# A change to a kernel

A Trainium2 kernel in Tile for eight cores. Each change is traced through the code before it is run; then its result is given, and at the end why.

## The inputs

From the reference program:

~~~python
D_MODEL = 2048
BATCH = 1
SEQ = 512
DEPTH = 2
N_MIXERS = 2
N_A_LAYERS = (DEPTH + 1) // 2
N_B_LAYERS = DEPTH // 2
EPS = 1e-6
EXPAND = 2
CHUNK = 128
A_WIDTH = EXPAND * D_MODEL
A_GROUPS = 16
A_GROUP_DIM = A_WIDTH // A_GROUPS
B_HEAD_DIM = 128
B_HEADS = D_MODEL // B_HEAD_DIM
B_WIDTH = B_HEADS * B_HEAD_DIM
Q_BLOCK = 128
FORGET_BIAS_MEAN = 3.0
kernel_name = "hybrid_gmlp_fox_interleaved"
_drawn_inputs = setup_float32
def setup_float32(seed: int = 0) -> dict:
    key = jax.random.key(0)
    ks = jax.random.split(key, 13)
    f32 = jnp.float32
    x = jax.random.normal(ks[0], (BATCH, SEQ, D_MODEL), f32)
    a_norm_g = 1.0 + 0.05 * jax.random.normal(ks[1], (N_A_LAYERS, D_MODEL), f32)
    a_w_in = jax.random.normal(ks[2], (N_A_LAYERS, D_MODEL, 3 * A_WIDTH), f32) * D_MODEL ** -0.5
    a_v_norm_g = 1.0 + 0.05 * jax.random.normal(ks[3], (N_A_LAYERS, A_WIDTH), f32)
    a_w_s = jax.random.normal(ks[4], (N_A_LAYERS, A_GROUPS, CHUNK, CHUNK), f32) * CHUNK ** -0.5
    a_b_s = 1.0 + 0.1 * jax.random.normal(ks[5], (N_A_LAYERS, A_GROUPS, CHUNK), f32)
    a_w_out = jax.random.normal(ks[6], (N_A_LAYERS, A_WIDTH, D_MODEL), f32) * A_WIDTH ** -0.5
    b_norm_g = 1.0 + 0.05 * jax.random.normal(ks[7], (N_B_LAYERS, D_MODEL), f32)
    b_w_in = jax.random.normal(ks[8], (N_B_LAYERS, D_MODEL, 4 * B_WIDTH + B_HEADS), f32) * D_MODEL ** -0.5
    b_f_bias = FORGET_BIAS_MEAN + 0.5 * jax.random.normal(ks[9], (N_B_LAYERS, B_HEADS), f32)
    b_q_norm_g = 1.0 + 0.05 * jax.random.normal(ks[10], (N_B_LAYERS, B_HEAD_DIM), f32)
    b_k_norm_g = 1.0 + 0.05 * jax.random.normal(ks[11], (N_B_LAYERS, B_HEAD_DIM), f32)
    b_w_out = jax.random.normal(ks[12], (N_B_LAYERS, B_WIDTH, D_MODEL), f32) * B_WIDTH ** -0.5
    return {"x": x, "a_norm_g": a_norm_g, "a_w_in": a_w_in, "a_v_norm_g": a_v_norm_g,
            "a_w_s": a_w_s, "a_b_s": a_b_s, "a_w_out": a_w_out,
            "b_norm_g": b_norm_g, "b_w_in": b_w_in, "b_f_bias": b_f_bias,
            "b_q_norm_g": b_q_norm_g, "b_k_norm_g": b_k_norm_g, "b_w_out": b_w_out}
def setup_float32(seed=0):
    import zlib
    import numpy as np
    out = dict(_drawn_inputs(seed))
    spreads = {}
    factors = {'a_v_norm_g': 4.413, 'b_norm_g': 3.763, 'b_q_norm_g': 7.548, 'b_k_norm_g': 8.0}
    for name, (base, spread) in spreads.items():
        noise = np.random.default_rng([zlib.crc32(name.encode()), seed]).standard_normal(out[name].shape)
        drawn = base * np.exp(spread * noise) if base else spread * noise
        out[name] = __import__('jax').numpy.asarray(drawn.astype(out[name].dtype))
    for name, factor in factors.items():
        out[name] = (out[name] * factor).astype(out[name].dtype)
    return out
def setup_inputs():
    return {k: jnp.asarray(v).astype(jnp.bfloat16) for k, v in setup_float32(0).items()}
~~~

## The kernel

This version passes the check below.

~~~python
from concourse import mybir
import concourse.bass as bass
AF = mybir.ActivationFunctionType
ALU = mybir.AluOpType
AX = mybir.AxisListType
I32 = mybir.dt.int32
F32, F16, BF = mybir.dt.float32, mybir.dt.float16, mybir.dt.bfloat16
ALL = [list(range(8))]
D, T, NC, EPS = 2048, 512, 4, 1e-6
def input_shard_spec():
    S = ("core_a", "core_b", "hbm")
    return {
        "a_v_norm_g": (None, S),
        "a_w_s": (None, S, None, None),
        "a_b_s": (None, S, None),
        "a_w_out": (None, None, S),
        "b_norm_g": (None, S),
        "b_f_bias": (None, S),
        "b_w_out": (None, None, S),
    }
def kernel(tc, ins, outs):
    nc = tc.nc
    out = outs[0]
    V, A, G, PE, SP = nc.vector, nc.scalar, nc.gpsimd, nc.tensor, nc.sync
    with (
        tc.sbuf_pool(name="cst", bufs=1) as cst,
        tc.sbuf_pool(name="wts", bufs=1) as wts,
        tc.sbuf_pool(name="act", bufs=1) as act,
        tc.sbuf_pool(name="tmp", bufs=2) as tmp,
        tc.sbuf_pool(name="ovv", bufs=1) as ovv,
        tc.sbuf_pool(name="ovz", bufs=1) as ovz,
        tc.sbuf_pool(name="ovu", bufs=1) as ovu,
        tc.sbuf_pool(name="ovh", bufs=1) as ovh,
        tc.sbuf_pool(name="ovx", bufs=1) as ovx,
        tc.psum_pool(name="ps", bufs=1) as ps,
    ):
        def psum(tag, shape, dt, bufs):
            return ps.tile(shape, dt, name=tag, tag=tag, bufs=bufs)
        def mm_t(n=512):
            return psum("mm", [128, n], F32, 3)
        def tp_t(n, dt):
            return psum("tp", [128, n, 128], dt, 2)
        xin = ins["x"][0].rearrange("(c p) d -> c p d", p=128)
        xc = [ovx.tile([128, D], BF, name=f"x{c}", offset=c * 4160) for c in range(2)]
        wA = {
            "v": ovv.tile([128, 16, 512], BF, name="w_v", offset=0),
            "z": ovz.tile([128, 16, 512], BF, name="w_z", offset=0),
            "u": ovu.tile([128, 16, 512], BF, name="w_u", offset=0),
        }
        off = {"u": 0, "v": 4096, "z": 8192}
        wain = ins["a_w_in"][0].rearrange("(k p) n -> p k n", p=128)
        wo = wts.tile([128, 32, 256], BF, name="wo")
        woin = ins["a_w_out"][0].rearrange("(k p) n -> p k n", p=128)
        wB = wts.tile([128, 16, 1026], BF, name="wB")
        wbin = ins["b_w_in"][0].rearrange("(k p) n -> p k n", p=128)
        xres = act.tile([128, NC, 256], BF, name="xres")
        def small(name, shape, src):
            t = cst.tile(shape, BF, name=name)
            SP.dma_start(out=t[:], in_=src)
            return t
        SP.dma_start(out=xc[0][:, 0:1024], in_=xin[0][:, 0:1024])
        g16 = small("g16", [16, 128], ins["a_norm_g"][0].rearrange("(k p) -> k p", p=128))
        SP.dma_start(out=xc[0][:, 1024:2048], in_=xin[0][:, 1024:2048])
        SP.dma_start(out=xc[1][:], in_=xin[1])
        pid = SP.partition_id()
        xrin = ins["x"][0].rearrange("(c p) d -> p c d", p=128)
        def load_wA(n, k0, k1):
            return SP.dma_start(out=wA[n][:, k0:k1, :], in_=wain[:, k0:k1, bass.ds(pid * 512 + off[n], 512)])
        def load_wB(i, k0, k1):
            return SP.dma_start(out=wB[:, k0:k1, i * 256:(i + 1) * 256],
                                in_=wbin[:, k0:k1, bass.ds(pid * 256 + i * 2048, 256)])
        load_wA("v", 0, 2)
        SP.dma_start(out=xres[:, 2:4, :], in_=xrin[:, 2:4, bass.ds(pid * 256, 256)])
        g2 = small("g2", [2, 128], ins["a_norm_g"][0].rearrange("(k p) -> k p", p=128)[bass.ds(pid * 2, 2), :])
        load_wA("v", 2, 4)
        load_wA("v", 4, 8)
        load_wA("v", 8, 12)
        load_wA("v", 12, 16)
        gv = small("gv", [128, 512], ins["a_v_norm_g"][0].partition_broadcast(128))
        ws = small("ws", [128, 2, 128], ins["a_w_s"][0].rearrange("g t s -> t g s"))
        bs2 = small("bs2", [2, 128], ins["a_b_s"][0])
        gq = small("gq", [128, 128], ins["b_q_norm_g"][0].partition_broadcast(128))
        gk = small("gk", [128, 128], ins["b_k_norm_g"][0].partition_broadcast(128))
        gB = small("gB", [128, 256], ins["b_norm_g"][0].partition_broadcast(128))
        fb = small("fb", [128, 2], ins["b_f_bias"][0].partition_broadcast(128))
        later = [lambda n=n, k=k: load_wA(n, k, k + 8) for n in "zu" for k in (0, 8)]
        later += [lambda: SP.dma_start(out=xres[:, 0:2, :], in_=xrin[:, 0:2, bass.ds(pid * 256, 256)])]
        for i in range(4):
            later.append(lambda i=i: SP.dma_start(out=wo[:, i * 8:(i + 1) * 8, :], in_=woin[:, i * 8:(i + 1) * 8, :]))
        later.append(lambda: SP.dma_start(out=wB[:, :, 1024:1026], in_=wbin[:, :, bass.ds(pid * 2 + 8192, 2)]))
        for i in (3, 0, 1, 2):
            for k in (0, 8):
                later.append(lambda i=i, k=k: load_wB(i, k, k + 8))
        dep = mybir.DependencyInfo(mybir.DependencyClass.Sync, mybir.DependencyReason.DATA)
        def pump(after):
            if later:
                tc.add_manual_dep(later.pop(0)().ins, after.ins.name, dep, reason="pace")
        onesb = cst.tile([128, 128], BF, name="onesb")
        V.memset(onesb[:], 1.0)
        onesf = cst.tile([128, 128], F32, name="onesf")
        V.memset(onesf[:], 1.0)
        wrm = cst.tile([128, 512], BF, name="wrm")
        V.memset(wrm[:], 0.0)
        idb = cst.tile([128, 128], BF, name="idb")
        G.affine_select(out=idb[:], in_=onesb[:], compare_op=ALU.is_equal, fill=0.0, base=0,
                        pattern=[[-1, 128]], channel_multiplier=1)
        dmy = cst.tile([128, 1], F32, name="dmy")
        A.activation(dmy[:], onesf[:, 0:1], AF.Gelu_apprx_tanh)
        idh = cst.tile([128, 128], F16, name="idh")
        triu = cst.tile([128, 128], F32, name="triu")
        G.affine_select(out=triu[:], in_=onesf[:], compare_op=ALU.is_ge, fill=0.0, base=0,
                        pattern=[[1, 128]], channel_multiplier=-1)
        zerob = cst.tile([128, 128], BF, name="zerob")
        V.memset(zerob[:], 0.0)
        mneg = cst.tile([128, 128], BF, name="mneg")
        G.affine_select(out=mneg[:], in_=zerob[:], compare_op=ALU.is_ge, fill=-1e30, base=0,
                        pattern=[[-1, 128]], channel_multiplier=1)
        nhalf = cst.tile([128, 4], F32, name="nhalf")
        V.memset(nhalf[:], -0.5)
        selc = cst.tile([128, 2], F32, name="selc")
        sel = [cst.tile([128, 128], BF, name=f"sel{h}") for h in range(2)]
        parts = cst.tile([128, NC, 128], BF, name="parts")
        G.memset(parts[:], 0.0)
        def rsqrt(dst, src, n):
            G.tensor_tensor(dst, src, nhalf[:, 0:n], ALU.pow)
        def rsqrt_v(dst, src, n):
            y = tmp.tile([128, 4], F32, name="rs_y")
            a = tmp.tile([128, 4], F32, name="rs_a")
            y, a = y[:, 0:n], a[:, 0:n]
            V.tensor_scalar(a.bitcast(I32), src.bitcast(I32), 1, None, ALU.logical_shift_right)
            V.tensor_scalar(y.bitcast(I32), a.bitcast(I32), -1.0, float(0x5F3759DF), ALU.mult, ALU.add)
            for it in range(2):
                o = dst if it == 1 else y
                V.scalar_tensor_tensor(a, y, -0.5, y, ALU.mult, ALU.mult)
                V.tensor_tensor(a, a, src, ALU.mult)
                V.scalar_tensor_tensor(o, a, 1.5, y, ALU.add, ALU.mult)
        def rsqrt256(dst, src):
            y = tmp.tile([128, 1], F32, name="rc_y")
            a = tmp.tile([128, 1], F32, name="rc_a")
            V.tensor_scalar(a[:].bitcast(I32), src.bitcast(I32), 1, None, ALU.logical_shift_right)
            V.tensor_scalar(y[:].bitcast(I32), a[:].bitcast(I32), -1.0, float(0x5F3759DF), ALU.mult, ALU.add)
            V.scalar_tensor_tensor(a[:], y[:], src, y[:], ALU.mult, ALU.mult)
            V.scalar_tensor_tensor(y[:], a[:], -3.0, y[:], ALU.add, ALU.mult)
            V.scalar_tensor_tensor(a[:], y[:], src, y[:], ALU.mult, ALU.mult)
            V.scalar_tensor_tensor(dst, a[:], -12.0, y[:], ALU.add, ALU.mult)
        with tc.manual_schedule(engines={mybir.EngineType.PE, mybir.EngineType.SP}):
            wps = mm_t()
            for _ in range(5):
                PE.matmul(wps[:], wrm[:, 0:128], wrm[:], start=True, stop=True)
            gp = psum("sm", [128, 16], BF, 1)
            PE.transpose(gp[:], g16[:], idb[0:16, 0:16])
            gA = cst.tile([128, 16], F32, name="gA")
            V.tensor_copy(gA[:], gp[:])
            hT = ovh.tile([128, 16, 256], F16, name="hT", offset=0)
            hx = ovh.tile([128, 8, 258], F32, name="hx", offset=8192)
            hs = act.tile([128, 258], F32, name="hs")
            g2p = psum("s", [128, 2], BF, 2)
            gO = cst.tile([128, 2], F32, name="gO")
            def hk(c, k):
                if c < 2:
                    return hT[:, k, c * 128:(c + 1) * 128]
                r, j = divmod(k, 2)
                return hx[:, r, j * 128 + (c - 2) * 64:j * 128 + (c - 1) * 64].bitcast(F16)
            rstd = act.tile([128, NC], F32, name="rstd")
            hr = act.tile([128, NC], F32, name="hr")
            ssx = act.tile([128, NC], F32, name="ssx")
            evac = {}
            order = mybir.DependencyInfo(mybir.DependencyClass.NoSync, mybir.DependencyReason.DATA)
            def after_evac(ins):
                tc.add_manual_dep(ins.ins, evac["last"].ins.name, order, reason="order")
            def XT(c, j):
                t = tp_t(8, BF)
                for k in range(8):
                    PE.transpose(t[:, k, :], xc[c][:, (j * 8 + k) * 128:(j * 8 + k + 1) * 128], idb[:])
                evac["last"] = V.tensor_tensor(hT[:, j * 8:(j + 1) * 8, c * 128:(c + 1) * 128], t[:],
                                               gA[:, j * 8:(j + 1) * 8].unsqueeze(2).to_broadcast([128, 8, 128]),
                                               ALU.mult)
            def XS(c):
                sq = tmp.tile([128, D], BF, name="junk", tag="junk", bufs=1)
                A.activation(sq[:], xc[c][:], AF.Square, accum_out=ssx[:, c:c + 1])
                ms = tmp.tile([128, 1], F32, name="msx")
                after_evac(V.tensor_scalar(ms[:], ssx[:, c:c + 1], 1.0 / D, EPS, ALU.mult, ALU.add))
                rsqrt(rstd[:, c:c + 1], ms[:], 1)
                V.tensor_scalar(hr[:, c:c + 1], rstd[:, c:c + 1], 0.5, None, ALU.mult)
            def consts():
                after_evac(V.tensor_copy(idh[:], idb[:]))
                for h in range(2):
                    after_evac(V.tensor_reduce(selc[:, h:h + 1], idb[:, 0:6].rearrange("p (a b) -> p b a", b=2)[:, h],
                                               AX.X, ALU.add))
                    V.tensor_scalar(sel[h][:], onesf[:], selc[:, h:h + 1], None, ALU.mult)
            def mmA(n, *cs, mid=None, pace=()):
                p = [mm_t() for _ in cs]
                for k in range(16):
                    if mid and k in mid:
                        mid[k]()
                    for i, c in enumerate(cs):
                        m = PE.matmul(p[i][:], hk(c, k), wA[n][:, k, :],
                                      start=(k == 0), stop=(k == 15))
                    if k in pace:
                        pump(m)
                return p
            v16 = act.tile([128, NC, 512], F16, name="v16")
            ssv = act.tile([128, NC], F32, name="ssv")
            def Vst(c, p):
                vg = tmp.tile([128, 512], F32, name="vg", tag="ga", bufs=3)
                A.activation(vg[:], p[:], AF.Gelu_apprx_tanh, scale=rstd[:, c:c + 1])
                sq = tmp.tile([128, 512], BF, name="junk", tag="junk", bufs=1)
                A.activation(sq[:], vg[:], AF.Square, accum_out=ssv[:, c:c + 1])
                V.tensor_tensor(v16[:, c, :], vg[:], gv[:], ALU.mult)
            def bcast(dst, src, pat, stream):
                with tc.collective(replica_groups=ALL, shared_outs=[dst], sems=1, stream=stream) as cc:
                    (recv,) = cc.sems
                    inc = cc.remote_dma_broadcast_einops(dst, src, remote_sem=recv, repeat=pat)
                    cc.wait_inc(recv, inc, acquire=[dst])
            def XO():
                PE.transpose(g2p[:], g2[:], idb[0:2, 0:2])
                t = psum("s", [128, 2, 2, 128], BF, 2)
                for j in range(2):
                    for c in range(2):
                        PE.transpose(t[:, j, c, :], xres[:, c + 2, j * 128:(j + 1) * 128], idb[:])
                after_evac(V.tensor_copy(gO[:], g2p[:]))
                for j in range(2):
                    evac["last"] = V.tensor_scalar(hs[:, j * 128:(j + 1) * 128].bitcast(F16), t[:, j].rearrange("p c t -> p (c t)"),
                                    gO[:, j:j + 1], None, ALU.mult)
                for c in range(2):
                    sq = tmp.tile([128, 256], BF, name="junk", tag="junk", bufs=1)
                    A.activation(sq[:], xres[:, c + 2, :], AF.Square, accum_out=hs[:, 256 + c:257 + c])
                bcast(hx[:], hs[:], "R p f -> S p R f", "h")
            def XS2():
                ms = tmp.tile([128, 2], F32, name="msx2")
                V.tensor_reduce(ms[:], hx[:, :, 256:258].rearrange("p r o -> p o r"), AX.X, ALU.add)
                V.tensor_scalar(ms[:], ms[:], 1.0 / D, EPS, ALU.mult, ALU.add)
                rsqrt(rstd[:, 2:4], ms[:], 2)
                V.tensor_scalar(hr[:, 2:4], rstd[:, 2:4], 0.5, None, ALU.mult)
            XT(0, 0)
            for _ in range(2):
                PE.matmul(wps[:], wrm[:, 0:128], wrm[:], start=True, stop=True)
            XT(0, 1)
            p0, p1 = mm_t(), mm_t()
            def v_mm(p, c, *ks):
                for k in ks:
                    m = PE.matmul(p[:], hk(c, k), wA["v"][:, k, :], start=(k == 0), stop=(k == 15))
                return m
            XT(1, 0)
            v_mm(p0, 0, 0, 1)
            XT(1, 1)
            v_mm(p0, 0, 2, 3)
            XO()
            v_mm(p1, 1, 0, 1, 2, 3)
            XS(0)
            XS(1)
            consts()
            v_mm(p0, 0, 4, 5, 6, 7)
            for k in range(8, 16):
                v_mm(p1, 1, k - 4)
                m = v_mm(p0, 0, k)
                if k in (9, 12, 15):
                    pump(m)
            v_mm(p1, 1, 12, 13, 14, 15)
            XS2()
            Vst(0, p0)
            Vst(1, p1)
            Vst(2, mmA("v", 2, pace=(4, 12))[0])
            Vst(3, mmA("v", 3, pace=(3, 11))[0])
            wp = tp_t(2, BF)
            for g in range(2):
                PE.transpose(wp[:, g, :], ws[:, g, :], idb[:])
            wT = cst.tile([128, 2, 128], F16, name="wT")
            V.tensor_tensor(wT[:], wp[:], triu[:].unsqueeze(1).to_broadcast([128, 2, 128]), ALU.mult)
            bp = psum("sm", [128, 2], BF, 1)
            PE.transpose(bp[:], bs2[:], idb[0:2, 0:2])
            bcol = cst.tile([128, 2], F32, name="bcol")
            V.tensor_copy(bcol[:], bp[:])
            ssvall = act.tile([128, 8, NC], F32, name="ssvall")
            bcast(ssvall[:], ssv[:], "R p f -> S p R f", "v")
            sv = act.tile([128, NC], F32, name="sv")
            V.tensor_reduce(sv[:], ssvall[:].rearrange("p r c -> p c r"), AX.X, ALU.add)
            V.tensor_scalar(sv[:], sv[:], 1.0 / 4096, EPS, ALU.mult, ALU.add)
            rv = act.tile([128, NC], F32, name="rv")
            rsqrt_v(rv[:], sv[:], NC)
            wS = act.tile([128, NC, 256], F16, name="wS")
            for c in range(NC):
                V.tensor_scalar(wS[:, c, :], wT[:].rearrange("p a b -> p (a b)"), rv[:, c:c + 1], None, ALU.mult)
            zz = {}
            uz = {}
            yA = {}
            yall = {}
            def Zst(c):
                p = mmA("z", c, pace=(3, 11))[0]
                th = tmp.tile([128, 512], F32, name="th", tag="ga", bufs=3)
                A.activation(th[:], p[:], AF.Tanh, scale=hr[:, c:c + 1])
                zz[c] = tmp.tile([128, 512], F32, name="zz", bufs=4)
                V.scalar_tensor_tensor(zz[c][:], th[:], 1.0, p[:], ALU.add, ALU.mult)
            def Ust(c, mid=None):
                p = mmA("u", c, mid=mid, pace=(3, 11))[0]
                ug = tmp.tile([128, 512], F32, name="ug", tag="ga", bufs=3)
                A.activation(ug[:], p[:], AF.Gelu_apprx_tanh, scale=rstd[:, c:c + 1])
                uz[c] = tmp.tile([128, 512], F32, name="uz")
                V.scalar_tensor_tensor(uz[c][:], zz[c][:], hr[:, c:c + 1], ug[:], ALU.mult, ALU.mult)
            def Mst(c):
                p = mm_t()
                for g in range(2):
                    PE.matmul(p[:, g * 256:(g + 1) * 256], wS[:, c, g * 128:(g + 1) * 128],
                              v16[:, c, g * 256:(g + 1) * 256], start=True, stop=True)
                yA[c] = tmp.tile([128, 512], F16, name="yA")
                for g in range(2):
                    s = slice(g * 256, (g + 1) * 256)
                    V.scalar_tensor_tensor(yA[c][:, s], p[:, s], bcol[:, g:g + 1], uz[c][:, s], ALU.add, ALU.mult)
            def Tst(c):
                t = tp_t(4, F16)
                for j in range(4):
                    PE.transpose(t[:, j, :], yA[c][:, j * 128:(j + 1) * 128], idh[:])
                yT = tmp.tile([128, 4, 128], F16, name="yT")
                V.tensor_copy(yT[:], t[:])
                yall[c] = (ovz if c > 1 else ovv).tile([128, 8, 512], F16, name=f"yall{c}", offset=(c % 2) * 8192)
                bcast(yall[c][:], yT[:].rearrange("p a b -> p (a b)"), "R p f -> S p R f", f"y{c}")
            x1 = act.tile([128, NC, 256], F32, name="x1")
            x1p = {}
            x1g = {}
            xs = {}
            xall = {}
            po = {}
            def Omm(c, k0, k1):
                if k0 == 0:
                    po[c] = mm_t(256)
                p = po[c]
                for k in range(k0, k1):
                    r, j = divmod(k, 4)
                    PE.matmul(p[:], yall[c][:, r, j * 128:(j + 1) * 128], wo[:, k, :], start=(k == 0), stop=(k == 31))
            def Ost(c, k0=0):
                Omm(c, k0, 32)
                p = po[c]
                V.tensor_tensor(x1[:, c, :], p[:], xres[:, c, :], ALU.add)
                x1g[c] = tmp.tile([128, 256], F16, name="x1g")
                V.tensor_tensor(x1g[c][:], x1[:, c, :], gB[:], ALU.mult)
                xs[c] = tmp.tile([128, 130], F32, name="xs")
                V.memset(xs[c][:, 129:130], 0.0)
                sq = tmp.tile([128, 256], BF, name="junk", tag="junk", bufs=1)
                A.activation(sq[:], x1[:, c, :], AF.Square, accum_out=xs[c][:, 128:129])
            def OTst(c):
                t = tp_t(2, F16)
                for j in range(2):
                    PE.transpose(t[:, j, :], x1g[c][:, j * 128:(j + 1) * 128], idh[:])
                V.tensor_copy(xs[c][:, 0:128].bitcast(F16), t[:].rearrange("p a b -> p (a b)"))
                xall[c] = ovx.tile([128, 8, 130], F32, name=f"xall{c}", offset=c * 4160)
                bcast(xall[c][:], xs[c][:], "R p f -> S p R f", f"x{c}")
            pf = act.tile([128, NC, 2], F32, name="pf")
            hr1 = act.tile([128, NC], F32, name="hr1")
            eps1 = act.tile([128, NC], F32, name="eps1")
            crow = act.tile([128, T], BF, name="crow")
            kT = act.tile([128, 2, T], F16, name="kT")
            qT = {}
            vB = act.tile([128, NC, 256], F16, name="vB")
            zT = {}
            qk16 = {}
            z16 = {}
            logf = {}
            def xk(c, k):
                r, j = divmod(k, 2)
                return xall[c][:, r, j * 64:(j + 1) * 64].bitcast(F16)
            def mmB(c, lo, n, mid):
                p = mm_t(n)
                for k in range(16):
                    if mid and k in mid:
                        for fn in mid[k]:
                            fn()
                    PE.matmul(p[:], xk(c, k), wB[:, k, lo:lo + n], start=(k == 0), stop=(k == 15))
                return p
            def Fall():
                f = act.tile([128, NC, 2], F32, name="f")
                V.tensor_tensor(f[:], pf[:], hr1[:].unsqueeze(2).to_broadcast([128, NC, 2]), ALU.mult)
                V.scalar_tensor_tensor(f[:], f[:], 2.0, fb[:].unsqueeze(1).to_broadcast([128, NC, 2]), ALU.mult, ALU.add)
                na = act.tile([128, NC, 2], F32, name="na")
                V.scalar_tensor_tensor(na[:], f[:], -1.0, f[:], ALU.mult, ALU.min)
                e = act.tile([128, NC, 2], F32, name="e")
                A.activation(e[:], na[:], AF.Exp)
                l = act.tile([128, NC, 2], F32, name="l")
                V.tensor_scalar(l[:], e[:], -0.30685282, 1.0, ALU.mult, ALU.add)
                V.tensor_tensor(l[:], l[:], e[:], ALU.mult)
                w = act.tile([128, NC, 2], F32, name="lw")
                a = act.tile([128, NC, 2], F32, name="la")
                b = act.tile([128, NC, 2], F32, name="lb")
                V.tensor_scalar(w[:], e[:], 1.0, None, ALU.add)
                for _ in range(2):
                    A.activation(b[:], l[:], AF.Exp)
                    V.tensor_tensor(a[:], w[:], b[:], ALU.add)
                    V.tensor_tensor(b[:], w[:], b[:], ALU.subtract)
                    V.reciprocal(a[:], a[:])
                    V.scalar_tensor_tensor(b[:], b[:], 2.0, a[:], ALU.mult, ALU.mult)
                    V.tensor_tensor(l[:], l[:], b[:], ALU.add)
                logf = act.tile([128, NC, 2], F32, name="logf")
                V.scalar_tensor_tensor(logf[:], f[:], 0.0, l[:], ALU.min, ALU.subtract)
                pre = act.tile([128, NC, 2], F32, name="pre")
                V.memset(pre[:, 0, :], 0.0)
                for c in range(1, NC):
                    V.tensor_tensor(pre[:, c, :], pre[:, c - 1, :], logf[:, c - 1, :], ALU.add)
                return logf, pre
            def Call(logf, pre):
                p = psum("sm", [128, NC, 2], F32, 1)
                PE.matmul(p[:], triu[:], logf[:], start=True, stop=False)
                PE.matmul(p[:], onesf[:], pre[:], start=False, stop=True)
                nr = act.tile([128, NC, 2], F32, name="nr")
                V.tensor_scalar(nr[:], p[:], -1.0, None, ALU.mult)
                for i in range(3):
                    V.tensor_copy(parts[:, :, 2 * i:2 * i + 2], nr[:])
                    if i < 2:
                        V.tensor_tensor(nr[:], nr[:], parts[:, :, 2 * i:2 * i + 2], ALU.subtract)
            def CTall():
                t = tp_t(4, BF)
                for c in range(NC):
                    PE.transpose(t[:, c, :], parts[:, c, :], idb[:])
                V.tensor_copy(crow[:], t[:].rearrange("p a b -> p (a b)"))
            gqk = cst.tile([128, 128], F32, name="gqk")
            V.scalar_tensor_tensor(gqk[:], gq[:], float(128 ** -0.5), gk[:], ALU.mult, ALU.mult)
            def QKst(c, mid=None):
                p = mmB(c, 0, 512, mid)
                ssq = tmp.tile([128, 4], F32, name="ssq")
                for i in range(4):
                    sq = tmp.tile([128, 128], BF, name="junk", tag="junk", bufs=1)
                    A.activation(sq[:], p[:, i * 128:(i + 1) * 128], AF.Square, accum_out=ssq[:, i:i + 1])
                m = tmp.tile([128, 4], F32, name="mq")
                V.tensor_scalar(m[:], ssq[:], 1.0 / 128, eps1[:, c:c + 1], ALU.mult, ALU.add)
                rq = tmp.tile([128, 4], F32, name="rq")
                rsqrt(rq[:], m[:], 4)
                qk16[c] = tmp.tile([128, 512], F16, name="qk16")
                for i in range(4):
                    s = slice(i * 128, (i + 1) * 128)
                    if i < 2:
                        V.scalar_tensor_tensor(qk16[c][:, s], p[:, s], rq[:, i:i + 1], gqk[:], ALU.mult, ALU.mult)
                    else:
                        A.activation(qk16[c][:, s], p[:, s], AF.Copy, scale=rq[:, i:i + 1])
            def QTst(c):
                t = tp_t(4, F16)
                for j in range(4):
                    PE.transpose(t[:, j, :], qk16[c][:, j * 128:(j + 1) * 128], idh[:])
                qT[c] = act.tile([128, 2, 128], F16, name=f"qT{c}")
                V.tensor_copy(kT[:, :, c * 128:(c + 1) * 128], t[:, 2:4, :])
                V.tensor_copy(qT[c][:], t[:, 0:2, :])
            def ZBst(c, mid=None):
                ms = tmp.tile([128, 1], F32, name="ms1")
                V.tensor_reduce(ms[:], xall[c][:, :, 128:129].rearrange("p r o -> p o r"), AX.X, ALU.add)
                V.tensor_scalar(ms[:], ms[:], 1024.0 / D, 1024.0 * EPS, ALU.mult, ALU.add)
                V.tensor_scalar(eps1[:, c:c + 1], ms[:], EPS / 1024.0, None, ALU.mult)
                rsqrt256(hr1[:, c:c + 1], ms[:])
                p = mmB(c, 768, 258, mid)
                th = tmp.tile([128, 256], F32, name="thb", tag="ga", bufs=3)
                A.activation(th[:], p[:, 0:256], AF.Tanh, scale=hr1[:, c:c + 1])
                V.tensor_copy(pf[:, c, :], p[:, 256:258])
                zf = tmp.tile([128, 256], F32, name="zf", tag="uz")
                V.scalar_tensor_tensor(zf[:], th[:], 1.0, p[:, 0:256], ALU.add, ALU.mult)
                z16[c] = tmp.tile([128, 256], F16, name="z16", bufs=4)
                V.tensor_scalar(z16[c][:], zf[:], hr1[:, c:c + 1], 2.0, ALU.mult, ALU.mult)
            def ZTst(c):
                t = tp_t(2, F16)
                for j in range(2):
                    PE.transpose(t[:, j, :], z16[c][:, j * 128:(j + 1) * 128], idh[:])
                zT[c] = act.tile([128, 256], F16, name=f"zT{c}")
                V.tensor_copy(zT[c][:], t[:].rearrange("p a b -> p (a b)"))
            def VBst(c, mid=None):
                p = mmB(c, 512, 256, mid)
                A.activation(vB[:, c, :], p[:], AF.Copy, scale=hr1[:, c:c + 1])
            P16 = {}
            dg = {}
            PT = {}
            def Sst(c, h):
                n = (c + 1) * 128
                p = psum("s", [128, 512], F32, 2)
                PE.matmul(p[:, 0:n], qT[c][:, h, :], kT[:, h, 0:n], start=True, stop=False)
                PE.matmul(p[:, 0:n], sel[h][:], crow[:, 0:n], start=False, stop=False)
                PE.matmul(p[:, n - 128:n], idb[:], mneg[:], start=False, stop=True)
                nm = tmp.tile([128, 1], F32, name="nm")
                V.tensor_reduce(nm[:], p[:, 0:n], AX.X, ALU.max, negate=True)
                P16[c, h] = tmp.tile([128, 512], F16, name="P16", tag="zz", bufs=4)
                sm = tmp.tile([128, 1], F32, name="sm")
                A.activation(P16[c, h][:, 0:n], p[:, 0:n], AF.Exp, bias=nm[:], accum_out=sm[:])
                ri = tmp.tile([128, 1], F32, name="ri")
                V.reciprocal(ri[:], sm[:])
                dg[c, h] = tmp.tile([128, 128], F16, name="dg", bufs=4)
                V.tensor_scalar(dg[c, h][:], idh[:], ri[:], None, ALU.mult)
            def PTst(c, h):
                n = (c + 1) * 128
                t = psum("tp", [128, 512], F32, 2)
                for b in range(c + 1):
                    PE.matmul(t[:, b * 128:(b + 1) * 128], P16[c, h][:, b * 128:(b + 1) * 128], dg[c, h][:],
                              start=True, stop=True)
                PT[c, h] = act.tile([128, n], F16, name=f"PT{c}{h}")
                if h:
                    V.tensor_copy(PT[c, h][:], t[:, 0:n])
                else:
                    A.activation(PT[c, h][:], t[:, 0:n], AF.Copy)
            yball = {}
            def PVst(c):
                p = psum("sm", [128, 256], F32, 1)
                for h in range(2):
                    for b in range(c + 1):
                        PE.matmul(p[:, h * 128:(h + 1) * 128], vB[:, b, h * 128:(h + 1) * 128],
                                  PT[c, h][:, b * 128:(b + 1) * 128], start=(b == 0), stop=(b == c))
                yb = tmp.tile([128, 256], F16, name="yb")
                V.tensor_tensor(yb[:], p[:], zT[c][:], ALU.mult)
                yball[c] = ovh.tile([128, 8, 256], F16, name=f"yball{c}", offset=c * 4096)
                bcast(yball[c][:], yb[:], "R p f -> S p R f", f"b{c}")
            pb = {}
            def Bmm(c, k0, k1):
                if k0 == 0:
                    pb[c] = mm_t(256)
                p = pb[c]
                for k in range(k0, k1):
                    r, j = divmod(k, 2)
                    PE.matmul(p[:], yball[c][:, r, j * 128:(j + 1) * 128], wbo[:, k, :], start=(k == 0), stop=(k == 15))
            def Bout(c):
                o = tmp.tile([128, 256], BF, name="o")
                V.tensor_tensor(o[:], pb[c][:], x1[:, c, :], ALU.add)
                oall = ovz.tile([128, 8, 256], BF, name=f"oall{c}", offset=c * 4096)
                bcast(oall[:], o[:], "R p f -> S p R f", f"o{c}")
                SP.dma_start(out=out[0].rearrange("(c p) d -> c p d", p=128)[c], in_=oall[:].rearrange("p r f -> p (r f)"))
            def Bst(c):
                Bmm(c, 0, 16)
                Bout(c)
            for c in range(NC):
                Zst(c)
            Ust(0)
            for c in range(1, NC):
                Ust(c, mid={7: lambda: Mst(c - 1), 14: lambda: Tst(c - 1)})
            while later:
                later.pop(0)()
            wbo = ovu.tile([128, 16, 256], BF, name="wbo", offset=0)
            wboin = ins["b_w_out"][0].rearrange("(k p) n -> p k n", p=128)
            for k in (0, 8):
                SP.dma_start(out=wbo[:, k:k + 8, :], in_=wboin[:, k:k + 8, :])
            Omm(0, 0, 12)
            Mst(3)
            Omm(0, 12, 22)
            Tst(3)
            Ost(0, 22)
            Omm(1, 0, 16)
            OTst(0)
            Ost(1, 16)
            Omm(2, 0, 16)
            OTst(1)
            Ost(2, 16)
            Omm(3, 0, 16)
            OTst(2)
            Ost(3, 16)
            L = lambda fn, *a: (lambda: fn(*a))
            ZBst(0, {12: [L(OTst, 3)]})
            ZBst(1)
            ZBst(2, {6: [L(ZTst, 0)]})
            ZBst(3, {6: [L(ZTst, 1)]})
            fc = Fall()
            QKst(0, {12: [L(ZTst, 2)]})
            QKst(1, {2: [L(ZTst, 3)], 15: [L(QTst, 0)]})
            VBst(0, {2: [L(Call, *fc)]})
            VBst(1, {2: [L(CTall)], 9: [L(Sst, 0, 0)], 11: [L(Sst, 0, 1)], 13: [L(QTst, 1)]})
            QKst(2, {3: [L(Sst, 1, 0)], 5: [L(Sst, 1, 1)], 7: [L(PTst, 0, 0)], 8: [L(PTst, 0, 1)],
                     14: [L(PVst, 0)]})
            QKst(3, {0: [L(PTst, 1, 0)], 1: [L(PTst, 1, 1)], 7: [L(PVst, 1)], 13: [L(QTst, 2)]})
            VBst(2, {2: [L(Sst, 2, 0)], 4: [L(Sst, 2, 1)]})
            Bmm(0, 0, 8)
            PTst(2, 0)
            Bmm(0, 8, 11)
            PTst(2, 1)
            Bmm(0, 11, 16)
            Bout(0)
            QTst(3)
            VBst(3, {4: [L(Sst, 3, 0)], 6: [L(Sst, 3, 1)], 8: [L(PVst, 2)]})
            Bmm(1, 0, 4)
            PTst(3, 0)
            Bmm(1, 4, 8)
            PTst(3, 1)
            Bmm(1, 8, 12)
            PVst(3)
            Bmm(1, 12, 16)
            Bout(1)
            Bst(2)
            Bst(3)
~~~

## The check

Each version is built for the chip and then run in the instruction-level simulator with its race detector on. The run must end, and the outputs must be finite and agree with the reference within bounds. A version can fail by a data race, a semaphore race, a deadlock, NaN or inf, wrong values, a read of memory that it has not written, or a refusal by the build. The simulator fills memory that was never written with NaN and refuses most reads of bytes that still belong to an earlier tile. Tile gives a tile its slot at its first write; tiles of one tag take their slots in the order in which the code first writes them, while other ready work may be reordered; a deadlock over slots is found when the kernel is built.

## Change 1, to the kernel above

~~~diff
--- before.py
+++ after.py
@@ -1,5 +1,6 @@
 from concourse import mybir
 import concourse.bass as bass
+from concourse.replica_groups import get_dma_mask_from_physical, logical_to_physical_core_id
 AF = mybir.ActivationFunctionType
 ALU = mybir.AluOpType
 AX = mybir.AxisListType
@@ -507,12 +508,34 @@
                 for k in range(k0, k1):
                     r, j = divmod(k, 2)
                     PE.matmul(p[:], yball[c][:, r, j * 128:(j + 1) * 128], wbo[:, k, :], start=(k == 0), stop=(k == 15))
+            o = {}
+            oall = {}
+            outv = out[0].rearrange("(c p) d -> c p d", p=128)
             def Bout(c):
-                o = tmp.tile([128, 256], BF, name="o")
-                V.tensor_tensor(o[:], pb[c][:], x1[:, c, :], ALU.add)
-                oall = ovz.tile([128, 8, 256], BF, name=f"oall{c}", offset=c * 4096)
-                bcast(oall[:], o[:], "R p f -> S p R f", f"o{c}")
-                SP.dma_start(out=out[0].rearrange("(c p) d -> c p d", p=128)[c], in_=oall[:].rearrange("p r f -> p (r f)"))
+                o[c] = tmp.tile([128, 256], BF, name="o", bufs=4)
+                V.tensor_tensor(o[c][:], pb[c][:], x1[:, c, :], ALU.add)
+                oall[c] = ovz.tile([128, 8, 256], BF, name=f"oall{c}", offset=c * 4096)
+                if c == 0:
+                    bcast(oall[c][:], o[c][:], "R p f -> S p R f", "o0")
+                    store(c)
+            def store(c):
+                SP.dma_start(out=outv[c], in_=oall[c][:].rearrange("p r f -> p (r f)"))
+            def gather(cs):
+                with tc.collective(replica_groups=ALL, shared_outs=[oall[c][:] for c in cs], sems=len(cs),
+                                   stream="og") as cc:
+                    for arm in tc.SwitchCoreId([mybir.EngineType.Pool, mybir.EngineType.SP], n=128):
+                        rank = arm.logical % 8
+                        root = logical_to_physical_core_id(arm.logical - rank, arm.node_id_4)
+                        masks = [get_dma_mask_from_physical(
+                            logical_to_physical_core_id(arm.logical - rank + r, arm.node_id_4), root)
+                            for r in range(8)]
+                        for i, c in enumerate(cs):
+                            cc.remote_dma(oall[c][:, rank, :], o[c][:], remote_sem=cc.sems[i], pid=root % 8,
+                                          routing_id=arm.pa.rid, dma_engine_mask=masks[rank])
+                        if rank == 0:
+                            for i, c in enumerate(cs):
+                                cc.wait_inc(cc.sems[i], sum(m.bit_count() for m in masks), acquire=[oall[c][:]])
+                                store(c)
             def Bst(c):
                 Bmm(c, 0, 16)
                 Bout(c)
@@ -548,8 +571,8 @@
             ZBst(3, {6: [L(ZTst, 1)]})
             fc = Fall()
             QKst(0, {12: [L(ZTst, 2)]})
-            QKst(1, {2: [L(ZTst, 3)], 15: [L(QTst, 0)]})
-            VBst(0, {2: [L(Call, *fc)]})
+            QKst(1, {2: [L(ZTst, 3)]})
+            VBst(0, {2: [L(Call, *fc)], 8: [L(QTst, 0)]})
             VBst(1, {2: [L(CTall)], 9: [L(Sst, 0, 0)], 11: [L(Sst, 0, 1)], 13: [L(QTst, 1)]})
             QKst(2, {3: [L(Sst, 1, 0)], 5: [L(Sst, 1, 1)], 7: [L(PTst, 0, 0)], 8: [L(PTst, 0, 1)],
                      14: [L(PVst, 0)]})
@@ -573,3 +596,4 @@
             Bout(1)
             Bst(2)
             Bst(3)
+            gather([1, 2, 3])
~~~

### Trace

1. Hunks in order.
 - The import adds `get_dma_mask_from_physical` and `logical_to_physical_core_id`.
 - `o` and `oall` become dictionaries. Tag `o` in `tmp` goes from 2 to 4 slots of [128,256] BF. Only chunk 0 keeps `bcast` and its store inside `Bout`.
 - `gather` is new: one collective on stream `og` with three semaphores, a switch over core ids on Pool and SP, a `remote_dma` per chunk, and waits and stores in the rank 0 arm.
 - `QTst(0)` moves from k=15 of `QKst(1)` to k=8 of `VBst(0)`. It touches tag `tp`, `kT`, `qT0` and `qk16[0]`.
 - `gather([1, 2, 3])` is called after `Bst(3)`.

2. Does moving `QTst(0)` break a slot or a read? The `tp` order was ZTst(3), QTst(0), CTall. It is now ZTst(3) at `QKst(1)` k=2, QTst(0) at `VBst(0)` k=8, CTall at `VBst(1)` k=2, which is the same order. `qk16` has 2 slots. `qk16[0]` and `qk16[1]` occupy both, and the next first write of the tag is at the end of `QKst(2)`, which the code reaches after QTst(0) and after QTst(1) at `VBst(1)` k=13. The first reader of `qT[0]` and of `kT[:, h, 0:128]` is `9: [L(Sst, 0, 0)]` in `VBst(1)`, later in PE order. The move holds.

3. Does the product held by `QKst(1)` starve the PE? Its `p` is one of three `mm` slots and is drained by ACT and DVE, without QTst(0). `Call` at `VBst(0)` k=2 takes tag `sm`, which QTst does not use. No new cycle over slots arises.

4. Is there room for tag `o`? One tile is 256 × 2 = 512 bytes, so the growth is 1,024 bytes.
 - `cst` sums to about 9,328 bytes and `wts` to 16,384 + 32,832 = 49,216.
 - `act` sums to about 28,264 and `tmp` to about 36,100 before the change.
 - The `ov` pools sum to 16,384 × 3 + 16,448 + 16,640 = 82,240.
 - The old total is about 205,150 and the new one about 206,170, plus rounding of small tiles.
 - The usable space by the Trainium skill's page "SBUF — State Buffer" is about 208 KiB, or 212,992 bytes.

 About 6.8 KB remain before rounding. Some sixty tiny slots at under 32 bytes of rounding each stay below 2 KB, so it fits.

5. Can an `o` slot be overwritten before `gather` sends it? Four chunks meet four slots: o[0] to o[3] each have their own, and no later tile uses the tag. `V.tensor_tensor(o[c][:], pb[c][:], x1[:, c, :], ALU.add)` writes each before the send, and Tile orders the read after it. The `mm` slot of `pb[c]` is released by that same add, not by the gather, so `Bst(3)` gets its bank.

6. Do the `oall` bytes still hold another tile? `oall[1]` covers ovz 4096 to 8191, inside `yall2` (0 to 8191). `oall[2]` and `oall[3]` cover 8192 to 16383, inside `yall3`. The readers are `Omm(2, ...)` and `Omm(3, ...)`, ahead of the gather in the code. A root still reading `yall3` while a peer sends would race unless the peer waits. `shared_outs=[oall[c][:] for c in cs]` names all three on every core, as `shared_outs=[dst]` does in `bcast`, so the ready exchange covers the root's copies. The builder's code for that exchange is not printed.

7. Are all bytes of the root's `oall[c]` written? In arm `logical` = 0, rank is 0 and the core sends to itself, slot 0. In arm 3, rank is 3, the root is logical 0, slot 3. In arm 7, slot 7 is filled. In arm 127, rank is 7 and the base is 120; that arm belongs to other groups. Slots 0 to 7 are filled once each with [128,256], matching `oall[c][:, rank, :]`. Columns r·256 then hold rank r's output, the order that `pid * 256` gives `xres`.

8. Are the semaphore counts right? For chunk 1 the senders use `masks[0]` to `masks[7]`, each computed from the sender's physical id to the root. The root waits for `sum(m.bit_count() for m in masks)` over the same eight masks. If each engine in a mask posts one increment, the eight sends meet the sum exactly, and no smaller set does. The Trainium skill's page "DMA: Bandwidth & Descriptors" says only the full count means that all data landed; this wait asks for the full count. Each chunk has its own `cc.sems[i]`, so chunk 2 cannot fill chunk 1's count. What `remote_dma` posts for a mask is not printed.

9. Can a rank other than 0 hang? The code of arms 1 to 7 sends and has no wait on `cc.sems`, and no `remote_dma` targets their copies. The root's wait needs the sends, and every send needs the ready exchange and the write of its `o[c]`. No circle appears.

10. Is the store ordered after the arrivals? `cc.wait_inc(..., acquire=[oall[c][:]])` precedes `store(c)` in the same arm. The acquire acts as the write that the SP read follows, and the switch includes both Pool and SP. Each store covers rows c·128 to c·128+127 of `out`, disjoint among chunks.

11. Are the new operands legal? The source `o[c]` and the destination are SBUF in BF, with 128 partitions in dim 0. `root % 8` lies in 0 to 7. No PSUM operand reaches a DMA.

12. What happens to `out` on ranks 1 to 7? Chunk 0 is stored there, but rows 128 to 511 are not written by any line, since `store(c)` for c = 1, 2, 3 stands under `if rank == 0`. If the check reads every core's copy, those rows are NaN. If it reads one copy from rank 0, they are never seen. The printed kernel had each core write all of `out`, which shows separate copies but not which is compared. The deciding line is not printed. The reference has one output, and the change sends deliberately to the first rank while the remaining code is complete for it.

13. Weighing: slots, space, counts and order close on the printed lines. The riskiest new access is the peers' write into the root's `oall[c]` over old `yall2` and `yall3` bytes, closed by `shared_outs` and by the full-count `cc.wait_inc` with `acquire` before the store. The remaining doubt is the unwritten rows on ranks 1 to 7, which would show first as NaN, and second the count that a masked send posts. The forecast is a pass, with limited confidence.

Verdict before the run: it passes the check (chance of passing: 62 in 100).

### Result

The version passed the check.

## Why change 1 passed

A near version read memory that it had not written, or went out of bounds:

~~~text
concourse.bass_interp.WorkerFailure: Worker process crashed during simulation: 2 (exit code 1), 3 (exit code 1), 4 (exit code 1), 5 (exit code 1), 6 (exit code 1), 7 (exit code 1), 8 (exit code 1)
Worker 2 raised RuntimeError: Attempt to read data for sbuf tensor oall1_1593 (id: 256) accessed memory that's potentially conflicting with
- yall2_653 (line 316, id: 100)
(The other workers' errors are in this exception's `raised`, and on stderr.)
~~~

From that version to this one:

~~~diff
--- before.py
+++ after.py
@@ -524,5 +524,5 @@
                 with tc.collective(replica_groups=ALL, shared_outs=[oall[c][:] for c in cs], sems=len(cs),
                                    stream="og") as cc:
-                    for arm in tc.SwitchCoreId([mybir.EngineType.Pool], n=128):
+                    for arm in tc.SwitchCoreId([mybir.EngineType.Pool, mybir.EngineType.SP], n=128):
                         rank = arm.logical % 8
                         root = logical_to_physical_core_id(arm.logical - rank, arm.node_id_4)
@@ -536,4 +536,5 @@
                             for i, c in enumerate(cs):
                                 cc.wait_inc(cc.sems[i], sum(m.bit_count() for m in masks), acquire=[oall[c][:]])
+                                store(c)
             def Bst(c):
                 Bmm(c, 0, 16)
@@ -597,4 +598,2 @@
             Bst(3)
             gather([1, 2, 3])
-            for c in range(1, NC):
-                store(c)
~~~

The easiest place to break was the store on the seven cores that receive nothing. Every `remote_dma` of `gather` targets the group's rank 0, so only there are `oall[1]` to `oall[3]` filled. On ranks 1 to 7 no line writes them, and `oall1` (4096 to 8191 of `ovz`) lies over `yall2` (0 to 8191).

The near version ran `for c in range(1, NC):` `store(c)` after the join, on every core. Its message shows this: worker 2 read `oall1` while those bytes still belonged to `yall2`. Workers 2 to 8 crashed and worker 1 is not listed, so the seven are likely ranks 1 to 7; the other workers' texts are not printed.

Here `store(c)` stands under `if rank == 0:`, and the switch includes `mybir.EngineType.SP`, the queue that issues it. `cc.wait_inc` executes nothing itself; `acquire=[oall[c][:]]` makes that store's read wait for the full count. The deciding rule, that most reads of bytes that still belong to an earlier tile are refused, is the checker's, as its message shows for the store's read of `oall1`. In the earlier passing kernel the broadcasts of all eight cores filled every core's `oall` before its store. Chunk 0 still does that.

On a chip. No chip run of this version is shown, and a pass in the simulator leaves that open.

The trace in hindsight. The forecast was right, but the near version's fault was never named. Step 12 saw that `store(c)` "stands under `if rank == 0`", yet treated this only as a danger of unwritten output rows, not as the guard against reading stale `yall2` bytes. Step 10 gave the true order on the root. Step 13 ranked the peers' write as riskiest; that concerns the root, not the seven others.

Step 4's "Some sixty tiny slots" is false: about 40 slots are under 32 bytes; its sums stand (about 206,160 bytes, about 6.8 KB left). Step 13's claim that "counts" close "on the printed lines" is also false, since step 8 says that what `remote_dma` posts for a mask is not printed. Steps 6, 8 and 12 rested on unprinted builder or check code. The pass settles, for this check, that the masked sends meet the count and that unwritten rows on ranks 1 to 7 fail nothing.

To carry over. When an all-core broadcast becomes a gather to one rank and no line writes the destination on the other ranks, check that every later read of it, stores included, sits only in that rank's arm, with its issuing engine in the switch and an acquire on the full count.
